# A change to a kernel

A Trainium2 kernel in Tile. Each change is traced through the code before it is run; then its result is given, and at the end why.

## The inputs

From the reference program:

~~~python
D_MODEL = 2048
BATCH = 1
SEQ = 256
DEPTH = 1
S5_WIDTH = D_MODEL // 2
S5_GROUP = 16
S5_GROUPS = S5_WIDTH // S5_GROUP
S5_STATE = 64
S5_DT_MIN = 0.001
S5_DT_MAX = 0.1
DN_HEADS = 8
DN_DK = 128
DN_DV = 128
DN_QK_WIDTH = DN_HEADS * DN_DK
DN_V_WIDTH = DN_HEADS * DN_DV
DN_CONV = 4
DN_CHUNK = 64
DN_DT_MIN = 0.001
DN_DT_MAX = 0.1
FFN_DIM = 5632
FFN_CONV = 3
NORM_EPS = 1e-6
OFF_U = S5_WIDTH
OFF_QKV = OFF_U + 2 * DN_QK_WIDTH + DN_V_WIDTH
OFF_Z = OFF_QKV + DN_V_WIDTH
OFF_BETA = OFF_Z + DN_HEADS
OFF_ALPHA = OFF_BETA + DN_HEADS
OFF_GS = OFF_ALPHA + D_MODEL
N_IN = OFF_GS + D_MODEL
SPLITS = [OFF_U, OFF_QKV, OFF_Z, OFF_BETA, OFF_ALPHA, OFF_GS]
GRID_W = 64
CTX_LEN = 256
D_MIX = D_MODEL
D_ATTN = D_MIX // 2
D_RWKV = D_MIX - D_ATTN
HEAD_DIM = 64
N_HEADS_A = D_ATTN // HEAD_DIM
N_KV_HEADS = 4
GQA_GROUP = N_HEADS_A // N_KV_HEADS
WINDOW = 128
BLOCK = 128
BAND = BLOCK + 2 * WINDOW
ROPE_BASE = 10000.0
RWKV_HEAD = 64
N_HEADS_R = D_RWKV // RWKV_HEAD
def setup_inputs(seed=0):
    out = dict(first_inputs(seed))
    for name, value in second_inputs(seed + 1).items():
        if name != "x":
            out[name + "_2"] = value
    return out
def setup_inputs(seed=0):
    import zlib
    import numpy as np
    out = dict(_drawn_inputs(seed))
    spreads = {}
    factors = {'mix_norm_w': 4.271,
     's5_log_dt': 38.352,
     's5_a_re': 64.0,
     's5_a_im': 38.128,
     's5_b_re': 52.584,
     's5_b_im': 54.912,
     's5_c_re': 53.32,
     's5_c_im': 53.736,
     'dn_norm_w': 8.0,
     'ffn_norm_w': 3.855,
     'final_norm_w': 2.742,
     'ada_b_2': 2.781,
     'norm1_g_2': 5.249,
     'norm2_g_2': 26.113,
     'attn_sink_2': 8.0,
     'w_up_2': 13.557,
     'k_k_2': 200.0,
     'k_a_2': 5.173,
     'lnx_g_2': 172.43,
     'lnx_b_2': 200.0,
     'w0_2': 3.664}
    for name, (base, spread) in spreads.items():
        noise = np.random.default_rng([zlib.crc32(name.encode()), seed]).standard_normal(out[name].shape)
        drawn = base * np.exp(spread * noise) if base else spread * noise
        out[name] = jnp.asarray(drawn.astype(out[name].dtype))
    for name, factor in factors.items():
        out[name] = (out[name] * factor).astype(out[name].dtype)
    return out
~~~

## The kernel

This version passes the check below. Parts that the changes do not touch are left out, as marked.

~~~python
import itertools
from contextlib import ExitStack
import numpy as np
import concourse.bass as bass
import concourse.tile as tile
from concourse import mybir
from concourse._compat import with_exitstack
F32 = mybir.dt.float32
F32R = mybir.dt.float32r
BF16 = mybir.dt.bfloat16
AF = mybir.ActivationFunctionType
ALU = mybir.AluOpType
# ... lines 13 to 42 left out
def _constants():
# ... lines 44 to 63 left out
    return np.concatenate([c[n].astype(np.float32) for n, _ in _CS], axis=1)
class Feat:
    def __init__(self, tiles):
        self.tiles = tiles
# ... lines 68 to 71 left out
class Kern:
# ... lines 73 to 78 left out
        self.ps = mk("ps", 1, space=PSUM)
# ... lines 80 to 83 left out
    def feat(self, n, name, dt=F32):
        return Feat([self.t4([128, 4, 256], dt, name=f"{name}{i}") for i in range(n // 4)])
# ... lines 86 to 91 left out
    def t4(self, shape, dt=F32, name="t4"):
        return self.pb.tile(shape, dt, tag="b4", name=name, bufs=self.N4)
    def tq(self, shape, dt=F32, name="tq"):
        return self.pb.tile(shape, dt, tag="q4", name=name, bufs=self.NQ)
# ... lines 96 to 101 left out
    def tiny(self, shape, dt=F32, name="tiny", bufs=1):
        return self.pc.tile(shape, dt, tag=name, name=name, bufs=bufs)
    def pm(self, shape, name="pm"):
        return self.ps.tile(shape, F32, tag="m", name=name, bufs=4)
    def pacc(self, name="acc"):
        return self.ps.tile([128, 2, 256], F32, tag="acc", name=name, bufs=3)
# ... lines 108 to 115 left out
    def setup(self):
# ... lines 117 to 136 left out
        self.part = self.pc.tile([128, 32, 4], F32, name="part")
# ... lines 138 to 141 left out
        w = self.pw.tile([128, 512], F32, tag="wa", name="w_ada", bufs=3)
        self.nc.sync.dma_start(w, src)
        return w
    def ada_cols(self):
# ... lines 146 to 151 left out
        for i, (sb, kt, g) in enumerate(steps):
# ... lines 153 to 163 left out
            pt = self.pacc(name="ada_t").rearrange("p a (b t) -> p (a b) t", b=2)
            for j in range(4):
                nc.tensor.transpose(pt[:, j], m[:, j], self.C("ident"))
            pq = pt.rearrange("p j (g r) -> p r g j", g=4)
# ... lines 168 to 175 left out
    def ada_rows(self, n0, n1):
# ... lines 177 to 181 left out
        for i, (q, n) in enumerate(steps):
# ... lines 183 to 191 left out
            nc.vector.scalar_tensor_tensor(w, w, 1.0, ps, ALU.mult, ALU.mult, accum_out=self.part[:, n - n0, q:q + 1])
            yield n
        m = self.mod[:, 0, n0:n1]
        nc.vector.reduce_sum(m, self.part[:, :n1 - n0], axis=mybir.AxisListType.X)
# ... lines 196 to 199 left out
    def ada_last(self):
        self.ada_end()
        self.tick_rate = 0.5
# ... lines 203 to 210 left out
        r = self.pw.tile([128, 2, 512], F32R, tag="wr", name="wr", bufs=self.NWR)
# ... lines 212 to 215 left out
    def dense(self, W, KT, c0, w, xh, xl, evac, r0=0):
# ... lines 217 to 220 left out
        banks = [self.pacc(name=f"acc{i}") for i in range(-(-nft // per))]
        for k0 in range(0, KT, 2):
            kb = min(2, KT - k0)
            wr, wl = self.wchunk(Wv[:, r0 + k0:r0 + k0 + kb, c0:c0 + w], kb, w)
            if k0 == 0 or k0 + 2 >= KT:
                order = [(b, part) for b in range(len(banks)) for part in range(2)]
            else:
                order = [(b, part) for part in range(2) for b in range(len(banks))]
            for b, part in order:
                for j in range(b * per, min(b * per + per, nft)):
# ... lines 231 to 233 left out
                    for k in range(kb):
                        kt = k0 + k
                        a = (wr, wl)[part][:, k, j * 128:j * 128 + m]
                        if part == 0:
# ... lines 238 to 241 left out
            self.ticks += self.tick_rate
# ... lines 243 to 249 left out
    tick_rate = 0.33
# ... lines 251 to 253 left out
    def sumsq(self, x, scale=None, nk=16):
        nc = self.nc
        ps = self.pm([128, 256], name="ss")
# ... lines 257 to 265 left out
        part = self.t1([128, 256], name="sspart")
        nc.scalar.copy(part, ps)
        tot = self.pm([128, 256], name="sstot")
        nc.tensor.matmul(tot, lhsT=self.ones, rhs=part, start=True, stop=True)
        return tot
    def rsqrt(self, ps, scale, bias, name="rs", out=None):
        nc = self.nc
        s = self.t1([128, 256], name="sqrt")
        nc.scalar.activation(s, ps, AF.Sqrt, scale=scale, bias=bias)
# ... lines 275 to 289 left out
    def qkv(self):
        nc = self.nc
        self.KQ = [self.t4([128, 2, 2, 256], name=f"KQ{i}") for i in range(4)]
# ... lines 293 to 316 left out
        for blk in order:
# ... lines 318 to 325 left out
        ps = self.pm([128, N], name="ns") if ps is None else ps
# ... lines 327 to 348 left out
    def l2(self, half):
        nc = self.nc
        KQ = lambda h: self.KQ[half * 2 + h // 2][:, h % 2]
# ... lines 352 to 365 left out
    def beta_alpha(self):
        nc = self.nc
        slab, used = self.t4([128, 1024], name="dn_small"), [0]
# ... lines 369 to 378 left out
        ps = self.pm([128, 4, 16], name="ba_t")
# ... lines 380 to 428 left out
    def decay(self):
# ... lines 430 to 433 left out
        Gd = self.tq([128, 16, 64], name="Gd")
        Bd = self.tq([128, 16, 64], name="Bd")
        nc.vector.tensor_tensor(Gd, b64(Pu[:, 0]), b16(self.C("eye2")), ALU.mult)
        nc.vector.tensor_tensor(Bd, b64(Pu[:, 1]), b16(self.C("eye2")), ALU.mult)
        dec = [self.tq([128, 16, 64], name=f"dec{i}") for i in range(2)]
# ... lines 439 to 458 left out
        for h in range(2):
            EG = self.tq([128, 16, 64], name="EG")
# ... lines 461 to 467 left out
            qe = self.t4([128, 4, 256], name="qe")
# ... lines 469 to 473 left out
    def inv(self, N):
# ... lines 475 to 486 left out
        R = self.t1([128, 16, 16], name="invR")
# ... lines 488 to 518 left out
    def merge(self, N, dT, dN, alloc=None):
# ... lines 520 to 524 left out
        DT = (alloc or self.tq)([128, U, 64], name="invDT64")
# ... lines 526 to 560 left out
    def deltanet(self):
# ... lines 562 to 565 left out
        N, A = self.tq([128, 16, 64], name="dn_N"), self.tq([128, 16, 64], name="dn_A")
# ... lines 567 to 579 left out
        KT = [self.tq([128, 8, 128], name=f"KT{i}") for i in range(2)]
        VB = [self.tq([128, 8, 128], name=f"VB{i}") for i in range(2)]
# ... lines 582 to 593 left out
        S = self.tq([128, 8, 128], name="dn_S")
        oT = [self.tq([128, 4, 256], name=f"dn_o{i}") for i in range(2)]
        for c in range(4):
# ... lines 597 to 611 left out
            po = [self.pm([128, 4, 64], name="dn_po") for _ in range(2)] if c else [None, None]
# ... lines 613 to 656 left out
        for blk in range(2):
            self.dense(self.a["w_in"], 16, 4096 + blk * 512, 512, self.hh, self.hl, evac_at(blk))
    def dn_out(self):
        nc = self.nc
        yh, yl = self.h_alloc("ydn", 8)
        nw = self.tiny([128, 1], name="dn_nw")
# ... lines 663 to 681 left out
        for blk in range(2):
# ... lines 683 to 716 left out
    def s5_setup(self):
        nc = self.nc
        v = nc.vector
        pool, used = [self.tq([128, 32, 32], name=f"s5_tmp{i}") for i in range(2)], [0]
# ... lines 721 to 731 left out
        self.mag = self.tiny([128, 32], name="s5_mag")
# ... lines 733 to 765 left out
        cT = [self.tq([128, 32, 32], name=f"s5_c{w}") for w in range(2)]
        for w in range(2):
            nc.sync.dma_start(cT[w], self.a["s5_cT"][:, w])
        CP = [self.tq([128, 32, 32], name=f"s5_cp{w}") for w in range(2)]
        CN = self.tq([128, 32, 32], name="s5_cn")
        tm = self.tq([128, 32, 32], name="s5_ct")
# ... lines 772 to 784 left out
        self.fab = self.tq([128, 2, 32, 16], name="s5_f")
# ... lines 786 to 796 left out
    def s5(self):
# ... lines 798 to 801 left out
        self.yS = Feat([self.tq([128, 4, 256], name=f"s5_y{i}") for i in range(2)])
        tabs = None
        for i8 in range(8):
            py = self.pm([128, 256], name="s5_py")
            bT = self.pb.tile([128, 2, 128], F32, tag="w_up", name="s5_b", bufs=1)
            nc.sync.dma_start(bT, self.a["s5_bT"][:, :, i8])
            for q0 in (0, 2):
# ... lines 809 to 820 left out
                pws = [self.pm([128, 2, 256], name="s5_pw") for _ in range(2)]
# ... lines 822 to 825 left out
                for e in range(2):
                    cb = tc_[:, e].unsqueeze(1).to_broadcast([128, 2, 256])
                    sb = ts_[:, e].unsqueeze(1).to_broadcast([128, 2, 256])
                    P12 = self.tq([128, 2, 2, 256], name="s5_p12")
# ... lines 830 to 856 left out
        for blk in range(4):
# ... lines 858 to 871 left out
        for blk in range(4):
# ... lines 873 to 880 left out
        for blk in range(4):
# ... lines 882 to 901 left out
        for blk in range(4):
# ... lines 903 to 923 left out
    def ffn(self, up_blocks, down, acc, acc_last=None, before_last=None):
        nsl = FF // 512
        cur = None
        for s in range(nsl + 1):
            val, nxt = up_blocks(s) if s < nsl else None, None
            if val is not None and (cur is None or s == nsl - 1):
                nxt = tuple(self.t4([128, 4, 256], F32R, name=f"hid{i}") for i in range(2))
# ... lines 931 to 943 left out
            if val is not None and nxt is None:
                nxt = tuple(self.t4([128, 4, 256], F32R, name=f"hid{i}") for i in range(2))
# ... lines 946 to 985 left out
    def mid_norms(self):
# ... lines 987 to 1000 left out
        for i in range(2):
            part = self.t1([128, 256], name="sspart")
            nc.scalar.copy(part, ss[:, i])
            tot = self.pm([128, 256], name="sstot")
            nc.tensor.matmul(tot, lhsT=self.ones, rhs=part, start=True, stop=True)
            if i == 0:
                r = self.rsqrt(tot, 1.0 / (32 * D), self.eps["e12"])
            else:
                self.s1 = part
                nc.scalar.copy(part, tot)
# ... lines 1011 to 1013 left out
    def x2_spill(self):
        nc = self.nc
        x = self.x1
        fw = self.P("final_norm_w")
        r = self.rsqrt(self.s1, 1.0 / (32 * D), self.eps["e6"])
        self.x2d = self.pd.tile([D, T], F32, name="x2d")
        xd = self.x2d.rearrange("(k p) t -> p k t", p=128)
        for i, t in enumerate(x.tiles):
            for k in range(4):
                kt = i * 4 + k
                nc.vector.scalar_tensor_tensor(x(kt), x(kt), fw[:, kt:kt + 1], r, ALU.mult, ALU.mult)
            nc.sync.dma_start(xd[:, i * 4:i * 4 + 4], t)
    def mod1(self):
        self.gs1 = self.tiny([128, 2, 16], name="gs1")
# ... lines 1028 to 1031 left out
        self.gfw, self.w2e = self.tiny([128, 16], name="gfw"), self.tiny([128, 16], name="w2e")
# ... lines 1033 to 1040 left out
    def rw_setup(self):
# ... lines 1042 to 1044 left out
        self.tsc = self.tiny([128, 32], name="ts_c0")[:, :29]
        v.scalar_tensor_tensor(self.tsc, mp, -1.0, mn, ALU.mult, ALU.subtract)
        v.tensor_scalar(self.tsc, self.tsc, 1.0, None, ALU.add)
        self.w0h = self.tiny([128, 16], name="w0h")
        self.a0h = self.tiny([128, 16], name="a0h")
        v.tensor_scalar(self.w0h, self.P("w0"), 0.5, None, ALU.mult)
        v.tensor_scalar(self.a0h, self.P("a0"), 0.5, None, ALU.mult)
        self.ka = self.tiny([128, 2, 8], name="ka")
        v.tensor_scalar(self.ka[:, 0], self.P("k_a"), 0.5, None, ALU.mult)
        v.tensor_scalar(self.ka[:, 1], self.P("k_a"), -0.5, 1.0, ALU.mult, ALU.add)
    def shift(self, dst, ps, j, m=128):
        nc = self.nc
        op, on = PV["ts_prev"][0] + j, PV["ts_next"][0] + j
        nc.scalar.activation(dst, ps, AF.Copy, scale=self.tsc[:m, j:j + 1])
# ... lines 1059 to 1061 left out
    def rw_lora(self, R, h, nm):
        nc = self.nc
        lo = self.t4([128, 2, 2, 256], name=nm + "lora")
# ... lines 1065 to 1075 left out
    def rw_cols(self, R, h, what, nm, half):
        for ch, c0, j0 in (("k", 2560, 8), ("v", 3584, 16), ("r", 1536, 0)):
            if ch in what:
                if half == 0:
                    R[ch] = Feat([])
                R[ch].tiles.append(self.t4([128, 4, 256], name=f"{nm}{ch}{half}"))
                def ev(i, ps, t=R[ch], j0=j0):
                    for j in range(2):
                        f = half * 4 + i * 2 + j
                        self.shift(t(f), ps[:, j], j0 + f)
                self.dense(self.a["w_in2"], 16, c0 + half * 512, 512, h[0], h[1], ev)
        if "k" in what:
            self.rw_kk(R, half)
# ... lines 1089 to 1098 left out
    def rw_kk(self, R, half):
# ... lines 1100 to 1107 left out
        R["kkn"][half] = self.inv_norms([sq(half * 4 + j) for j in range(4)], 256, "64", 0.0, floor=1e-12, s=s)
    def rw_front(self, R, hp, up, na, el, N, al):
# ... lines 1110 to 1150 left out
        AR = (al("AR") if na == 2 else self.t2)([128, 2, na, 256], name="rw_AR")
        for d in range(2):
            a3, k3, e3 = c3(AR[:, d, 0]), c3(rev(kk, d)), c3(E[:, d])
            v.tensor_tensor(a3[:, :, 1:], k3[:, :, 1:], e3[:, :, :63], ALU.mult)
            nc.scalar.copy(a3[:, :, 0:1], k3[:, :, 0:1])
            if na == 2:
                v.tensor_tensor(AR[:, d, 1], rev(R["r"](hp), d), E[:, d], ALU.mult)
# ... lines 1158 to 1166 left out
        for d in range(2):
            pss = [self.pm([128, 4, na, 64], name="rw_ps") for _ in range(2)]
            for c in range(4):
                cs = slice(c * 64, c * 64 + 64)
                for e in range(2):
                    nc.tensor.matmul(pss[e][:, c], lhsT=bk(d, c)[hs[e]], rhs=AR[hs[e], d, :, cs], start=True, stop=True)
# ... lines 1173 to 1175 left out
            pt = self.pm([128, 4, 128], name="rw_pt")
            for c in range(4):
                nc.tensor.transpose(pt[:, c], bk(d, c), self.C("ident"))
            nc.scalar.copy(BKT[:, d], pt)
        yield AR, M1, BKT, bon
    def rw_quad(self, R, hq, S, first, out, b4=()):
# ... lines 1182 to 1186 left out
        al = lambda n: self.t4 if n in b4 else self.tq
# ... lines 1188 to 1192 left out
        el = self.tiny([128, 2, 2, 4], name="rw_el", bufs=3)
# ... lines 1194 to 1244 left out
            else:
                px = self.pm([128, 2, 2, 64], name="rw_px")
                for p, d, e in pde:
                    nc.tensor.matmul(px[hs[e], p, d], lhsT=ARs[p][hs[e], d, 0, cs], rhs=S[hs[e], p, d], start=True,
                                     stop=True)
                X = self.t1([128, 2, 2, 64], name="rw_X")
                v.tensor_tensor(X, px, P2[:, :, :, c], ALU.add)
            if out:
                py = self.pm([128, 2, 2, 64], name="rw_py")
                for p, d, e in pde:
                    nc.tensor.matmul(py[hs[e], p, d], lhsT=S[hs[e], p, d], rhs=ARs[p][hs[e], d, 1, cs],
                                     start=p == d == 0, stop=False)
            pa = self.pm([128, 2, 2, 64], name="rw_pa")
            for p, d, e in pde:
                nc.tensor.matmul(pa[hs[e], p, d], lhsT=DT[hs[e], p * 8 + d * 4 + c], rhs=X[hs[e], p, d], start=True,
                                 stop=True)
            nc.scalar.copy(SAV[c // 2][h0, c % 2, :, :, 0], pa[h0])
            v.tensor_copy(SAV[c // 2][h1, c % 2, :, :, 1], pa[h1])
            if not out or c < 3:
                pS = self.pm([128, 2, 2, 64], name="rw_pS")
                for p, d, e in pde:
                    nc.tensor.matmul(pS[hs[e], p, d], lhsT=BKTs[p][:, d, c, e * 64:e * 64 + 64], rhs=sav(c, p, d, e),
                                     start=True, stop=True)
                elc = el[:, :, :, c:c + 1].to_broadcast([128, 2, 2, 64])
                if zero:
                    v.tensor_tensor(S, pS, elc, ALU.mult)
                else:
                    v.tensor_tensor(S, S, pS, ALU.add)
                    v.tensor_tensor(S, S, elc, ALU.mult)
            if out:
                for p, d, e in pde:
                    nc.tensor.matmul(py[hs[e], p, d], lhsT=sav(c, p, d, e), rhs=Ms[p][:, e, d, c], start=False,
                                     stop=p == d == 1)
                y = R["r"].pair(2 * hq)
                yf, yb = y[:, :, cs], y[:, :, (3 - c) * 64:(4 - c) * 64][:, :, ::-1]
                if c < 2:
                    nc.scalar.copy(yf, py[:, :, 0])
                    nc.scalar.copy(yb, py[:, :, 1])
                else:
                    v.tensor_tensor(yf, yf, py[:, :, 0], ALU.add)
                    v.tensor_tensor(yb, yb, py[:, :, 1], ALU.add)
    def ctx_cols(self, h):
        nc = self.nc
        self.ckd = self.pd.tile([512, T], F32, name="ckv")
        def ev(i, ps):
            t = self.te([128, 2, 256], name="ctx_kv")
            nc.scalar.copy(t, ps)
            nc.sync.dma_start(self.ckd.rearrange("(j p) t -> p j t", p=128)[:, 2 * i:2 * i + 2], t)
        self.dense(self.a["w_in2"], 16, 1024, 512, h[0], h[1], ev)
    def ctx_path(self):
        h = self.ctx_norm()
        self.Sst = self.t4([128, 8, 2, 64], name="rw_S")
        self.cR = R = {"kkn": [None, None]}
        self.rw_lora(R, h, "c")
        for half in range(2):
            self.rw_cols(R, h, "kv", "c", half)
        self.ctx_cols(h)
    def ctx_quads(self):
        qs = [self.rw_quad(self.cR, hq, self.Sst[:, 2 * hq:2 * hq + 2], True, False) for hq in range(4)]
        self.pipeline(qs)
    def early(self, qs):
        next(qs[0])
        for q, n in zip(qs, qs[1:] + [None]):
            for _ in range(2):
                next(q)
            if n is not None:
                next(n)
            self.run(q)
    def run(self, g):
        for _ in g:
            pass
    def pipeline(self, qs):
        for i, q in enumerate(qs):
            for _ in range(4):
                if i:
                    next(qs[i - 1], None)
                next(q)
        for _ in qs[-1]:
            pass
    def rw_x(self, half):
# ... lines 1325 to 1334 stand in the diff
        return self.rw_quad(self.rwR, hq, self.Sst[:, 2 * hq:2 * hq + 2], False, True, b4)
    def rw_out_gate(self):
        nc = self.nc
        g = self.rwR["g"]
        gu = [self.t4([128, 1024], name=f"g_up{i}") for i in range(2)]
        nc.sync.dma_start(gu[0], self.a["g_up"][0:128])
        nc.sync.dma_start(gu[1][:32], self.a["g_up"][128:160])
        self.rwG = self.feat(8, "rw_G")
        for j in range(0, 8, 2):
            pg = self.pacc(name="rw_pg")
            for i in range(2):
                cols = slice((j + i) * 128, (j + i) * 128 + 128)
                nc.tensor.matmul(pg[:, i], lhsT=gu[0][:, cols], rhs=g[:, 0], start=i == 0, stop=False)
                nc.tensor.matmul(pg[:, i], lhsT=gu[1][:32, cols], rhs=g[:32, 1], start=False, stop=i == 1)
            nc.scalar.copy(self.rwG.pair(j), pg)
        self.rwh, self.rwl = self.h_alloc("rw", 8)
    def rw_out(self, hq):
        nc = self.nc
        v = nc.vector
        y, bon = self.rwR["r"], self.rwR["v"]
        js = (2 * hq, 2 * hq + 1)
        ps_ = (lambda name: self.pacc(name=name)[:, 0]) if hq < 3 else lambda name: self.pm([128, 256], name=name)
        sb = self.te if hq < 3 else self.t1
        def sq(j):
            def f():
                pm = ps_("rw_mean")
                nc.tensor.matmul(pm, lhsT=self.C("bones"), rhs=y(j), start=True, stop=True)
                v.scalar_tensor_tensor(y(j), pm, -1.0 / 64, y(j), ALU.mult, ALU.add)
                t = sb([128, 256], name="sq")
                nc.scalar.activation(t, y(j), AF.Square)
                return t
            return f
        bc = self.inv_norms([sq(j) for j in js], 256, "64", self.eps["lnx"], 1.0 / 64, s=sb([128, 256], name="rw_nsq"),
                            ps=ps_("ns"))
        for i, j in enumerate(js):
            ps = ps_("rw_rs")
            bc(i, ps)
            v.scalar_tensor_tensor(y(j), y(j), self.P("lnx_g", j), ps, ALU.mult, ALU.mult)
            v.scalar_tensor_tensor(y(j), y(j), self.P("lnx_b", j), bon(j), ALU.add, ALU.add)
            v.tensor_tensor(y(j), y(j), self.rwG(j), ALU.mult)
            self.split(self.rwh(j), self.rwl(j), y(j))
    def attn_cols(self):
        nc = self.nc
        v = nc.vector
        rp = self.t4([128, 1024], name="rope")
        nc.sync.dma_start(rp[:, :896], self.a["rope"])
        perm, cos, sin = rp[:, 0:128], rp[:, 128:384], rp[:, 384:640]
        mi = self.t1([128, 3, 128], BF16, name="at_mi")
        self.amask, self.identb = mi[:, 0:2], mi[:, 2]
        v.tensor_copy(self.amask, rp[:, 640:896].rearrange("p (b k) -> p b k", b=2))
        v.tensor_copy(self.identb, self.C("ident"))
        c2 = lambda ap: ap.unsqueeze(1).to_broadcast([128, 2, 256])
        def rope(dst, ps, scale):
            raw = self.te([128, 2, 256], name="rope_raw")
            nc.scalar.activation(raw, ps, AF.Copy, scale=scale)
            pr = self.pacc(name="rope_ps")
            nc.tensor.matmul(pr.rearrange("p a t -> p (a t)"), lhsT=perm, rhs=raw.rearrange("p a t -> p (a t)"),
                             start=True, stop=True)
            t = self.te([128, 2, 256], name="rope_t")
            v.tensor_tensor(t, pr, c2(sin), ALU.mult)
            v.tensor_tensor(raw, raw, c2(cos), ALU.mult)
            v.tensor_tensor(dst, raw, t, ALU.add)
        self.qT = self.feat(8, "qT")
        W = self.a["w_in2"]
# ... lines 1399 to 1404 stand in the diff
                rope(kv[0], ps, 1.0)
            else:
                nc.scalar.copy(kv[1], ps)
        self.dense(W, 16, 1024, 512, self.hh, self.hl, ev)
        self.kd = [self.t4([128, 2, 2, 256], name=f"kd{f}") for f in range(2)]
        self.vt = self.t4([128, 4, 4, 64], name="vt")
        ck = self.ckd.rearrange("(j p) t -> p j t", p=128)
        cv = self.te([128, 2, 256], name="c_v")
        nc.sync.dma_start(cv, ck[:, 2:4])
        for s, (k, vv) in enumerate(((kv[0], kv[1]), (ck, cv))):
            for f in range(2):
                hf = slice(64 * f, 64 * f + 64)
                for o in (slice(0, 64), slice(64, 128)):
                    nc.sync.dma_start(self.kd[f][o][:, :, s], k[hf, 0:2])
            for tt in range(2):
                pv = self.pacc(name="at_pv")[:, 0].rearrange("p (f t) -> p f t", f=2)
                for f in range(2):
                    nc.tensor.transpose(pv[:, f], vv[:, f, tt * 128:tt * 128 + 128], self.C("ident"))
                nc.scalar.copy(self.vt[:, s * 2 + tt].rearrange("p a v -> p (a v)"), pv.rearrange("p f v -> p (f v)"))
    def attention(self):
        nc = self.nc
        v = nc.vector
        mx, lt, es = (self.tiny([128, 32], name=n) for n in ("s5_mag", "ts_c0", "at_es"))
        sk = self.P("sink")
        nsk = self.tiny([128, 16], name="at_nsk")
        v.tensor_scalar(nsk, sk, -1.0, None, ALU.mult)
        hf = (slice(0, 64), slice(64, 128))
# ... lines 1432 to 1441 stand in the diff
                v.tensor_tensor(QS[hf[1 - e], :, e], q2[hf[e]], QS[hf[e], :, e].bitcast(F32), ALU.subtract)
            for qb in range(2):
                pob = self.ps.tile([128, 2, 256], F32, tag="ada", name="at_po", bufs=1)
                po, rb = (pob[:, i].rearrange("p (f t) -> p f t", f=2) for i in range(2))
                qs = slice(qb * 128, qb * 128 + 128)
                i0 = (kvh * 2 + qb) * 4
# ... lines 1448 to 1454 stand in the diff
                                             start=i == 0, stop=False)
                    for e in range(2):
                        nc.tensor.matmul(ps[e][:, m0:m0 + 128], lhsT=self.identb, rhs=self.amask[:, qb], start=False,
                                         stop=True)
                    i = i0 + 2 * f
                    for e in range(2):
                        v.tensor_reduce(mx[:, i + e:i + e + 1], ps[e], AX.X, ALU.max)
                    n = mx[:, i:i + 2]
                    v.scalar_tensor_tensor(n, n, -1.0, nsk[:, 2 * j:2 * j + 2], ALU.mult, ALU.min)
                    PTs = []
# ... lines 1465 to 1471 stand in the diff
                        (nc.scalar.copy if e else v.tensor_copy)(PT, pt)
                        PTs.append(PT)
                    for kt in range(4):
                        for e in range(2):
                            nc.tensor.matmul(po[hf[e], f], lhsT=self.vt[:, kt, kvh], rhs=PTs[e][:, kt], start=kt == 0,
                                             stop=kt == 3)
                i4 = slice(i0, i0 + 4)
                v.tensor_tensor(es[:, i4], sk[:, kvh * 4:kvh * 4 + 4], mx[:, i4], ALU.add)
# ... lines 1480 to 1486 stand in the diff
                for f in range(2):
                    nc.tensor.matmul(rb[:, f], lhsT=self.C("bc64")[0:4, 128 * f:128 * f + 128], rhs=rs, start=True,
                                     stop=True)
                rc = self.te([128, 2, 128], name="at_rc")
                nc.scalar.copy(rc, rb)
                v.tensor_tensor(self.qT.pair(kvh * 2)[:, :, qs], po, rc, ALU.mult)
    def attn_split(self):
        self.ath, self.atl = self.h_alloc("at", 8)
        for i in range(2):
            self.split(self.ath.tiles[i], self.atl.tiles[i], self.qT.tiles[i])
    def x3_load(self):
        self.x3 = self.feat_load(16, "x3_", self.x2d)
    def w_out2(self, half):
        xh, xl = (self.rwh, self.rwl) if half else (self.ath, self.atl)
        for blk in range(4):
            def ev(i, ps, blk=blk):
                for j in range(2):
                    self.acc_mod(blk * 4 + i * 2 + j, ps[:, j], 32)
            self.dense(self.a["w_out2"], 8, blk * 512, 512, xh, xl, ev, r0=8 * half)
    def acc_mod(self, f, ps, col):
        d = self.x3(f)
        self.nc.vector.scalar_tensor_tensor(d, ps, self.mod[:, 0, col + f:col + f + 1], d, ALU.mult, ALU.add)
    def ffn2(self):
        nc = self.nc
        v = nc.vector
        g2 = self.tiny([128, 16], name="gs2")
        v.scalar_tensor_tensor(g2, self.mod[:, 0, 64:80], 1.0, self.P("norm2_g"), ALU.add, ALU.mult)
        x = self.x3
        hh, hl = self.norm_x(x, lambda kt: g2[:, kt:kt + 1], lambda kt: self.mod[:, 0, 48 + kt:49 + kt])
        def up(s):
            acts = []
            def ev_a(i, ps):
                h = self.te([128, 2, 256], name="fth")
                nc.scalar.activation(h, ps, AF.Tanh, scale=0.5)
                v.scalar_tensor_tensor(h, h, 1.0, ps, ALU.add, ALU.mult)
                acts.append(h)
            def ev_v(i, ps, th, tl):
                t = acts[i]
                v.scalar_tensor_tensor(t, t, 0.5, ps, ALU.mult, ALU.mult)
                self.split(th[:, 2 * i:2 * i + 2], tl[:, 2 * i:2 * i + 2], t)
            self.dense(self.a["w1"], 16, s * 512, 512, hh, hl, ev_a)
            return lambda th, tl: self.dense(self.a["w3"], 16, s * 512, 512, hh, hl,
                                             lambda i, ps: ev_v(i, ps, th, tl))
        y = Feat([self.tq([128, 4, 256], name=f"ffn_y{i}") for i in range(4)])
        def acc(s, j, ps):
            o = y.pair(j)
            if s == 0:
                nc.scalar.copy(o, ps)
            else:
                v.tensor_tensor(o, o, ps, ALU.add)
        def acc_last(j, ps):
            for i in range(2):
                self.acc_mod(j + i, ps[:, i], 80)
        def before_last():
            self.ada_end()
            for f in range(16):
                self.acc_mod(f, y(f), 80)
        self.ffn(up, self.a["w2"], acc, acc_last, before_last)
    def final(self, out):
        nc = self.nc
        x = self.x3
        r = self.rsqrt(self.sumsq(x), 1.0 / (32 * D), self.eps["e6"])
        ov = out.rearrange("(k p) t -> p k t", p=128)
        for k4 in range(4):
            for k in range(4):
                kt = k4 * 4 + k
                nc.vector.scalar_tensor_tensor(x(kt), x(kt), self.P("final_norm_g", kt), r, ALU.mult, ALU.mult)
                if k % 2:
                    nc.sync.dma_start(ov[:, kt - 1:kt + 1], x.pair(kt - 1))
    def program(self, out):
        self.setup()
        self.norm1()
        self.ada_start()
        self.qkv()
        self.deltanet()
        self.z_gate()
        self.u_proj()
        self.dn_out()
        self.s5_setup()
        self.s5()
        self.dn_proj()
        self.gs_gate()
        self.s5_out()
# ... lines 1570 to 1576 stand in the diff
        self.ffn1_norm()
# ... lines 1578 to 1590 stand in the diff
        self.rw_out_gate()
        for hq in range(4):
            self.rw_out(hq)
        self.w_out2(1)
        self.ada_last()
        self.ffn2()
        self.final(out)
def _rope():
    p = np.arange(128)[:, None]
    d = p % 64
    t = np.arange(256)[None, :]
    freq = (1.0 / (np.float32(10000.0) ** (np.arange(16, dtype=np.float32) / np.float32(16)))).astype(np.float32)
    pos = np.where(d // 32 == 0, t // 64, t % 64).astype(np.float32)
    ang = (pos * freq[d % 16]).astype(np.float32).astype(np.float64)
    f = np.arange(128)[None, :]
    perm = np.where((f % 32 < 16) & (p == f + 16), -1.0, 0.0) + np.where((f % 32 >= 16) & (p == f - 16), 1.0, 0.0)
    k = np.arange(128)[None, :]
    m = np.concatenate([np.where(k <= p, 0.0, -1e30), np.where(k >= p, 0.0, -1e30)], axis=1)
    return np.concatenate([perm, np.cos(ang), np.sin(ang), m], axis=1).astype(np.float32)
@with_exitstack
def kernel_body(ctx: ExitStack, tc: tile.TileContext, arrays: dict, out: bass.AP):
    Kern(ctx, tc, arrays).program(out)
def _feature_major(v, n):
    v = np.asarray(v).reshape(-1)
    o = np.zeros((n * 128,), v.dtype)
    o[:v.size] = v
    return o.reshape(n, 128).T
def _replicated(v):
    v = np.asarray(v).reshape(1, -1)
    return np.broadcast_to(v, (128, v.shape[1]))
_PV_FROM = {
    "c": "c_2", "c_ctx": "c_ctx_2", "ada_b": "ada_b_2", "norm1_g": "norm1_g_2", "norm2_g": "norm2_g_2",
    "ts_prev": "ts_prev_2", "ts_next": "ts_next_2", "w0": "w0_2", "a0": "a0_2", "k_k": "k_k_2", "k_a": "k_a_2",
    "r_k": "r_k_2", "lnx_g": "lnx_g_2", "lnx_b": "lnx_b_2", "final_norm_g": "final_norm_g_2",
}
_PV_REPLICATED = {"a_log": "dn_a_log", "dt_bias": "dn_dt_bias", "sink": "attn_sink_2"}
_WEIGHTS = {
    "w_in": "w_in", "glu_w": "s5_glu_w", "dn_proj": "dn_proj_w", "w_out": "w_out", "ffn_up": "ffn_up",
    "ffn_down": "ffn_down", "ada_w": "ada_w_2", "w_in2": "w_in_2", "w_out2": "w_out_2", "w1": "ffn_w1_2",
    "w3": "ffn_w3_2", "w2": "ffn_w2_2", "g_up": "g_up_2",
}
def _s5_bT(b):
    b = b[0].reshape(8, 4, 2, 64, 16)
    o = np.zeros((4, 2, 16, 8, 2, 64), b.dtype)
    for e in range(2):
        o[:, e, :, :, e, :] = b[:, :, e].transpose(1, 3, 0, 2)
    return o.reshape(128, 8, 128)
def _s5_cT(c):
    c = c[0].reshape(32, 2, 16, 64)
    o = np.zeros((2, 64, 32, 2, 16), c.dtype)
    for e in range(2):
        o[e, :, :, e, :] = c[:, e].transpose(2, 0, 1)
    return o.reshape(128, 32, 32)
def _layout(inputs):
    g = lambda n: np.asarray(inputs[n])
    cols = []
    for n, w in _PV:
        if n in _PV_REPLICATED:
            cols.append(_replicated(g(_PV_REPLICATED[n])))
        elif n == "s5_log_dt":
            cols.append(_feature_major(np.repeat(g(n).reshape(-1), 64), w))
        else:
            cols.append(_feature_major(g(_PV_FROM.get(n, n)), w))
    a = {"pv": np.concatenate(cols, axis=1), "cst": _constants(), "rope": _rope()}
    a["xT"] = g("x")[0].T
    a["ctxT"] = g("ctx_2")[0].T
    for n, src in _WEIGHTS.items():
        a[n] = g(src)[0]
    a["ada_w"] = a["ada_w"][:, :4096]
    a["ada_wT"] = g("ada_w_2")[0][:, 4096:].T
    a["w_up"] = g("w_up_2").reshape(128, 1024)
    a["a_up"] = g("a_up_2").reshape(128, 1024)
    a["s5_bT"] = np.stack([_s5_bT(g("s5_b_re")), _s5_bT(g("s5_b_im"))], axis=1)
    a["s5_cT"] = np.stack([_s5_cT(g("s5_c_re")), _s5_cT(g("s5_c_im"))], axis=1)
    return {n: np.ascontiguousarray(v) for n, v in a.items()}
def kernel(**inputs):
    import concourse.bacc as bacc
    from concourse.bass_utils import run_bass_kernel_spmd
    nc = bacc.Bacc("TRN2", target_bir_lowering=False, num_devices=1)
    arrays = {f"in_{n}_dram": v for n, v in _layout(inputs).items()}
# ... lines 1671 to 1679 left out
~~~

## The check

Each version is built for the chip and then run in the instruction-level simulator with its race detector on. The run must end, and the outputs must be finite and agree with the reference within bounds. A version can fail by a data race, a semaphore race, a deadlock, NaN or inf, wrong values, a read of memory that it has not written, or a refusal by the build. The simulator fills memory that was never written with NaN and refuses most reads of bytes that still belong to an earlier tile. Tile gives a tile its slot at its first write; tiles of one tag take their slots in the order in which the code first writes them, while other ready work may be reordered; a deadlock over slots is found when the kernel is built. The race detector takes semaphore waits and drains, with what follows from them, as order. Queue order serves between TensorE's matmuls and transposes, except in the row-tile case below; on another engine it does not order a compute instruction's write after an earlier compute instruction's read, whatever the distance. It also counts as data races, when nothing orders them, two engines on one PSUM bank and 32-partition quadrant, reads included; two matmuls from different row tiles of one tiling mode into one bank and quadrant; and two Pool instructions in which different Q7 cores both read or both write the same 16 partitions, the cores being counted from each operand's start partition. A wait on an engine's compute instruction covers its earlier compute instructions. Most reads of SBUF or PSUM bytes last written under another tensor's name are refused, padding included.

## Change 1, to the kernel above

~~~diff
--- before.py
+++ after.py
@@ -1325,10 +1325,8 @@
         h = (self.hh, self.hl)
         if half == 0:
             self.rwR = {"kkn": [None, None]}
-            self.rw_cols(self.rwR, h, "k", "x", 0)
-            self.x2_spill()
             self.rw_lora(self.rwR, h, "x")
-        self.rw_cols(self.rwR, h, "kvr"[1 - half:], "x", half)
+        self.rw_cols(self.rwR, h, "kvr", "x", half)
         if half:
             self.rw_gate(self.rwR, h)
     def rw_xq(self, hq, b4=()):
@@ -1399,6 +1397,8 @@
         for blk in range(2):
             self.dense(W, 16, blk * 512, 512, self.hh, self.hl,
                        lambda i, ps, blk=blk: rope(self.qT.pair(blk * 4 + i * 2), ps, 0.125))
+            if blk == 0:
+                self.x2_spill()
         kv = [self.te([128, 2, 256], name=f"x_kv{i}") for i in range(2)]
         def ev(i, ps):
             if i == 0:
@@ -1432,10 +1432,10 @@
         idn = self.C("ident")
         for kvh in range(4):
             k2 = self.kd[kvh % 2][:, kvh // 2]
-            KS = self.t4([128, 2, 2, 256], F32R, name="at_ks")
+            KS = self.tq([128, 2, 2, 256], F32R, name="at_ks")
             self.split(KS[:, 0], KS[:, 1], k2)
             q2 = self.qT.pair(kvh * 2)
-            QS = self.t4([128, 2, 2, 256], F32R, name="at_qs")
+            QS = self.tq([128, 2, 2, 256], F32R, name="at_qs")
             for e in range(2):
                 nc.scalar.copy(QS[hf[e], :, e], q2[hf[e]])
             for e in range(2):
@@ -1448,7 +1448,7 @@
                 m0 = 128 - 128 * qb
                 for f in range(2):
                     j = kvh * 2 + f
-                    ps = [self.pacc(name="at_ps").rearrange("p a t -> p (a t)") for _ in range(2)]
+                    ps = [self.pm([128, 512], name="at_ps") for _ in range(2)]
                     for e in range(2):
                         for i in range(2):
                             nc.tensor.matmul(ps[e], lhsT=QS[:, f, e, qs], rhs=KS[:, i].rearrange("p s t -> p (s t)"),
@@ -1465,7 +1465,7 @@
                     for e in range(2):
                         p = self.te([128, 512], name="at_p")
                         nc.scalar.activation(p, ps[e], AF.Exp, bias=mx[:, i + e:i + e + 1], accum_out=lt[:, i + e:i + e + 1])
-                        pt = self.pacc(name="at_pt").rearrange("p a (b t) -> p (a b) t", b=2)
+                        pt = self.pm([128, 4, 128], name="at_pt")
                         for kt in range(4):
                             nc.tensor.transpose(pt[:, kt], p[:, kt * 128:kt * 128 + 128], idn)
                         PT = self.te([128, 4, 128], name="at_PT")
@@ -1480,7 +1480,7 @@
                 nc.scalar.activation(es[:, i4], es[:, i4], AF.Exp)
                 v.tensor_tensor(lt[:, i4], lt[:, i4], es[:, i4], ALU.add)
                 v.reciprocal(lt[:, i4], lt[:, i4])
-                rt = self.pacc(name="at_rt")[0:4, 0, 0:128]
+                rt = self.pm([128, 128], name="at_rt")[0:4]
                 nc.tensor.matmul(rt, lhsT=lt[:, i4], rhs=idn, start=True, stop=True)
                 rs = self.te([4, 128], name="at_rs")
                 nc.scalar.copy(rs, rt)
@@ -1570,7 +1570,7 @@
         self.glu()
         self.w_out1()
         self.ada_next()
-        self.tick_rate = 0.54
+        self.tick_rate = 0.58
         self.mod1()
         self.rw_setup()
         self.ctx_path()
@@ -1578,13 +1578,13 @@
         self.ctx_quads()
         self.ffn1()
         self.mid_norms()
-        self.rw_x(0)
-        self.run(self.rw_xq(0))
-        self.rw_x(1)
         self.attn_cols()
         self.ada_end()
         self.attention()
-        self.early([self.rw_xq(1, ()), self.rw_xq(2, ('AR',)), self.rw_xq(3, ('AR',))])
+        self.rw_x(0)
+        self.early([self.rw_xq(0), self.rw_xq(1)])
+        self.rw_x(1)
+        self.early([self.rw_xq(2, ('AR',)), self.rw_xq(3, ('AR',))])
         self.attn_split()
         self.x3_load()
         self.w_out2(0)
~~~

### Trace

1. The diff in order.
 - `rw_x`: the early k columns and `x2_spill` leave. `rw_lora` comes first, then "kvr" for either half (tags b4, acc, wr).
 - `attn_cols`: `x2_spill` runs after q block 0.
 - `attention`: `KS` and `QS` move from b4 to q4.
 - `at_ps` and `at_pt` move from acc (3 buffers) to m (4 buffers).
 - `at_rt` moves to m as [128,128], sliced to 4 rows.
 - `tick_rate` goes from 0.54 to 0.58.
 - `program`: `attn_cols`, `ada_end` and `attention` come before both `rw_x` calls. The quads run as two pairs, 0,1 and 2,3.

2. `rw_x` columns. Old half 0 sliced "kvr"[1:] = "vr" after an explicit "k"; half 1 used "kvr". The new code gives k, v, r for both halves, and `if half == 0: R[ch] = Feat([])` still precedes every append. Quad 0 reads features 0 and 1, quad 1 reads 2 and 3, all in half 0. Quads 2 and 3 read half 1, traced before them. The data coverage is complete.

3. `x2_spill`. It reads `self.x1` and `self.s1`, both written earlier in the program. `x2d` is read by `x3_load`, still later. `self.s1` is a t1 tile; it now stays live across `mi`, also t1, and the "sqrt" tile. The t1 count is on a left-out line, so the space there cannot be formed.

4. b4 at the spill. Live now, with both tiles of qT counted: `Sst` 1, rope 1, qT 2, x1 4, and hh/hl, 8 if each is four tiles: 16. The old code later held `Sst` 1, lora 1, k/v/r 6, hh/hl 8, rope 1 and qT 2 = 19 during `attn_cols`. Sixteen is below 19, so the spill point adds no b4 pressure.

5. PSUM shapes. `at_ps` [128,512] F32 is 2 KiB, one bank. `at_pt` [128,4,128] is also one bank. Live in one f trip: `ps[0]`, `ps[1]`, then one `at_pt` for e=0 and one for e=1: four of four. `at_rt` follows when these have been read. `rt` is [4,128], M=4 from `lt[:, i4]`, N=128, matching `rs`. Banks are 4 m + 3 acc + 1 ada = 8, unchanged. The m-tag sequence by itself does not lock.

6. `KS` and `QS` as F32R [128,2,2,256] are 4 KiB, the size of `[128,4,256]` tiles already in q4. Their operands keep their dtype and start partitions, so their matmuls stay legal. The q4 slot count is left out.

7. Quad pairs. `early` does one step of the first quad, two more, then one step of the next. Formerly quad 1 with `()` overlapped quad 2 with `('AR',)`, whose AR is in b4. Now quads 0 and 1 both take AR from q4. Is one more q4 tile available at that overlap? The quad body's middle lines and `NQ` are left out, so this remains a risk with no finding.

8. Small tiles reused by name. `rw_setup` has `self.tsc = self.tiny([128, 32], name="ts_c0")[:, :29]`. `tiny` makes the tag equal to the name, with `bufs=1`. `attention` has `mx, lt, es = (self.tiny([128, 32], name=n) for n in ("s5_mag", "ts_c0", "at_es"))`. So `lt` takes the single slot of the time-shift coefficients. Who reads `self.tsc` afterwards? `shift`: `nc.scalar.activation(dst, ps, AF.Copy, scale=self.tsc[:m, j:j + 1])`, called from `rw_cols`.

9. Before the change, both `rw_x` calls preceded `attention`, so every printed `shift` read came before `lt`'s first write. Afterwards all x-path reads, those of the 6 column sets over two halves among them, are traced after it. A tile's release depends on all its accessors, so the slot frees only after the last `shift` of `rw_x(1)`. `lt`'s first write is the `accum_out` of the first Exp, with kvh=0, qb=0, f=0, e=0. That Exp must therefore wait for the end of `rw_x(1)`.

10. Can `rw_x(0)` and `rw_x(1)` run ahead of that Exp? The same Exp is the first write of `at_p`, a te tile, and the first `at_pt` (tag m) transposes `at_p`. So every later te tile and every later m tile is held too, by first-write order in a tag. Quad 0 needs m (`pss`, `rw_pt`, `rw_px`), so no quad can finish. The dense blocks use acc, which `attention` no longer takes. Some column blocks could therefore go ahead.

11. Count b4 in that blocked state. `vt` 1 is read by attention and stays live, as does qT 2. Add `Sst` 1, hh/hl 8, lora 1, k/v/r half 0 3: 16. Half 1 adds 3: 19, plus whatever the gate takes. In the old code `kd` was first written after the last dense over hh/hl delivered `kv`, so hh/hl were then near release. The printed old demand with hh/hl live is only 19. The new blocked state needs as many, plus whatever the gate takes.

12. If `N4` is below that, `r` or `v` of half 1 waits for `vt`, which waits for attention, which waits for `lt`, which waits for the `shift` reads of half 1: a cycle. Any te or m tile on the way to a `shift` in lora, gate or columns closes the same cycle, as would an acc tile in a quad that drains through q4, te or m. `N4` and the bodies of `rw_lora` and `rw_gate` are left out. Only if all of these leave room can the scheduler hoist all of `rw_x` before the first Exp.

13. Would the alias instead be a stale read? The release waits on all accessors, so `lt` does not overwrite `tsc` early. The symptom is slot waiting, with no wrong coefficient.

14. Tick rate and `ada_end`. `at_po` uses the single ada bank after `ada_end()`. Ticks inside the later `rw_x` could start further ada work only if a generator is open; those lines are left out. `attention`'s ada tiles precede it in tag order.

15. Weighing. Data coverage, shapes and PSUM counts hold. The serious fault is the one-slot tag `ts_c0`: its second tile is now needed before the first tile's last readers, while attention holds b4, te and m resources. The likely first failure is a slot cycle found at the build. The extra q4 AR of step 7 points to the same class. Passing would need enough spare b4 slots and no te or m tile before any `shift`. The forecast is a deadlock.

Verdict before the run: it deadlocks (chance of passing: 15 in 100).

### Result

The version deadlocked.

~~~text
DeadlockException: Deadlock detected!
Tile w_up_25763 (needed by I-25764, InstDMACopy from kernel.py::1191) is waiting for a slot of tag 'w_up' (without tag= or offset=, a tile's tag is its name) of pool 'b' (bufs=1); all of that tag's slots are held by w_up_25483.
Tile a_up_25765 (needed by I-25766, InstDMACopy from kernel.py::1191) is waiting for a slot of tag 'a_up' (without tag= or offset=, a tile's tag is its name) of pool 'b' (bufs=1); all of that tag's slots are held by a_up_25485.
Tile w_ada_30626 (needed by I-30627, InstDMACopy from kernel.py::143) is waiting for a slot of tag 'wa' of pool 'w' (bufs=3); all of that tag's slots are held by w_ada_30554, w_ada_30556, w_ada_30563.
Tile ts_c0_23800 (needed by I-23825, InstActivation from kernel.py::1467) is waiting for a slot of tag 'ts_c0' (without tag= or offset=, a tile's tag is its name) of pool 'const' (bufs=1); all of that tag's slots are held by ts_c0_9510.
Tile wr_29259 (needed by I-29261, InstTensorCopy from kernel.py::213) is waiting for a slot of tag 'wr' (without tag= or offset=, a tile's tag is its name) of pool 'w' (bufs=2); all of that tag's slots are held by wr_29199, wr_29229.
Tile w_29353 (needed by I-29354, InstDMACopy from kernel.py::210) is waiting for a slot of tag 'w' (without tag= or offset=, a tile's tag is its name) of pool 'w' (bufs=3); all of that tag's slots are held by w_29257, w_29287, w_29323.
If the tiles on a line above must be live at the same time, raise bufs= for their tag or give some of them another tag.
  line 1676, in kernel: with tile.TileContext(nc, schedule_with_timeline_sim=True) as tc:
~~~

## Trying a fix

Steps 8 to 12 found it: ts_c0_23800, the `lt` of the Exp at line 1467, waits for ts_c0_9510, which is `self.tsc`. The w_up, a_up, wr, w and w_ada lines likely queue behind it. `lt` needs a tag without pending readers; `mx` can double as `es`, so no space is added.

~~~diff
--- before.py
+++ after.py
@@ -1425,5 +1425,6 @@
         nc = self.nc
         v = nc.vector
-        mx, lt, es = (self.tiny([128, 32], name=n) for n in ("s5_mag", "ts_c0", "at_es"))
+        mx, lt = (self.tiny([128, 32], name=n) for n in ("s5_mag", "at_lt"))
+        es = mx
         sk = self.P("sink")
         nsk = self.tiny([128, 16], name="at_nsk")
~~~

`lt` no longer waits for `shift`, so the first Exp can run and release te and m. Each group of four `mx` columns is overwritten only after its Exp biases were read, so the values stand, and `at_lt` takes the space that `at_es` had. The main risk left is q4: quads 0 and 1 overlap with both `rw_AR` tiles there, where the old overlaps put the later one in b4. That could be a second deadlock, hidden until now. Chance of passing: 62 in 100.

The patched version deadlocked.

~~~text
DeadlockException: Deadlock detected!
Tile w_up_28080 (needed by I-28081, InstDMACopy from kernel.py::1191) is waiting for a slot of tag 'w_up' (without tag= or offset=, a tile's tag is its name) of pool 'b' (bufs=1); all of that tag's slots are held by w_up_27800.
Tile a_up_28082 (needed by I-28083, InstDMACopy from kernel.py::1191) is waiting for a slot of tag 'a_up' (without tag= or offset=, a tile's tag is its name) of pool 'b' (bufs=1); all of that tag's slots are held by a_up_27802.
Tile rw_AR_25845 (needed by I-25847, InstTensorCopy from kernel.py::1155) is waiting for a slot of tag 'q4' of pool 'b' (bufs=11); all of that tag's slots are held by rw_AR_25522, rw_AR_25565, rw_AR_25802, rw_BKT_25576, rw_BKT_25618, rw_BK_25797, rw_BK_25840, rw_M1_25575, rw_M1_25617, rw_SAV0_25697, rw_SAV1_25698.
[cut]
~~~

### A second try, on top of the first

The first fault is gone: the printed lines no longer name `ts_c0`. Step 7's risk, which it hid, now shows; the message is cut after the q4 line. Tag q4 has 11 slots. By the numbers, the earlier quad likely holds 8: two AR, two M1, two BKT, SAV0 and SAV1. The later quad holds BK_25797, AR_25802 and BK_25840, which makes 11, and rw_AR_25845 is the twelfth. `early` traces that `next(n)` before `run(q)`, and the tail of the first quad likely needs what queues behind this tile. The change made quads 0 and 1 overlap with default `b4`, where the old overlaps gave the later quad `('AR',)`. The repair takes the later quad's AR pair off q4. Giving it to quad 1 restores the old split; quad 3 has it.

~~~diff
--- before.py
+++ after.py
@@ -1584,5 +1584,5 @@
         self.attention()
         self.rw_x(0)
-        self.early([self.rw_xq(0), self.rw_xq(1)])
+        self.early([self.rw_xq(0), self.rw_xq(1, ('AR',))])
         self.rw_x(1)
         self.early([self.rw_xq(2, ('AR',)), self.rw_xq(3, ('AR',))])
~~~

At the overlap q4 then holds 8 + 2 = 10 of 11, as when the old quad 1 overlapped quad 2. Tag b4 carries two more, 15 + 2 = 17 by the trace's count, under the old 19. They are written before the half 1 columns and freed by quad 1, which needs none of those. Quads 2 and 3 need less q4. The cut part of the message and the unprinted `rw_gate` leave some risk. Chance of passing: 77 in 100.

The patched version passed the check.

The patched version passed, in the simulator and not on a chip. Both hunks cure slot faults. The `mx` hunk, run alone, still deadlocked; the AR hunk alone was never run. "both `rw_AR` tiles there" undercounts: four are involved, two for each quad. The roles of the eight q4 holders and what the first quad's tail needs were inferred partly from left-out lines. Given up: quad 1's AR in q4. The same name reuse remains at `s5_mag`, safe while `self.mag` has no later reader.

## Why change 1 failed

A tile made by `tiny` has its name as its tag, and one slot unless `bufs` is passed. The second tile of such a one-slot tag is first written only after all accessors of the first are done, those traced later included. This follows from the stated slot rule and the release rule of step 9. An accessor traced later closes a cycle only if it depends on something that waits for that first write; here that link is likely the hold of step 10, and part of the code on it is left out. Before the change, both `rw_x` calls stood ahead of `attention`, which protected the shared name.

The second fault has its own rule. Where `early` traces the first step of a later quad ahead of the tail of the earlier one, and that tail needs something queued behind the later quad's tiles, q4 must have room for what the earlier quad still keeps and what the later one's first step holds at once. That the tail here has such a need is inferred. Before the change, quad 0 ran alone, and each later quad in an overlap took its AR from b4.

On a chip. The build stops while the instructions are being ordered, so no program exists and nothing reaches a chip.

The trace in hindsight. The forecast was right. Steps 8 and 9 decided the first deadlock: they name the tag, both tiles and the Exp, which the message confirms, and the late `shift` reads, which the message does not print but the code shows. The sums recount: 16 and 19 in step 4, four m banks in step 5, 16 and 19 in step 11.

Steps 11 and 12 rested on the unseen `N4` and the left-out bodies. The first message lists no b4, te or m tile as short of slots, so their b4 shortage is unsupported; step 10's hold by first-write order remains likely. The trace did not foresee the `wr`, `w`, `w_up`, `a_up` and `wa` lines.

Step 7's q4 doubt was well placed: the run with only the `ts_c0` fault mended stopped on it. Its "one more q4 tile" was low, since quad 1 asks for two AR tiles. The patched version puts both in b4.

To carry over. When a phase is moved past another, list every one-slot tag that the two share by name, and check that the last reader of the older tile is still traced before the first write of the newer one, or depends on nothing that waits for that write. Then recount each shared tag wherever the move makes two phases overlap anew.
